# A change to a kernel

A Trainium2 kernel in Tile. Each change is traced through the code before it is run; then its result is given, and at the end why.

## The inputs

From the reference program:

~~~python
D_MODEL = 1024
BATCH = 1
SEQ = 2048
DEPTH = 1
DEC_BATCH = 8
DEC_SEQ = 4
PAST_LEN = 8192
PAGE_SIZE = 128
HEAD_DIM = 64
N_ATT_HEADS = 8
ATT_WIDTH = N_ATT_HEADS * HEAD_DIM
ATT_SCALE = HEAD_DIM ** -0.5
DILATED_GROUPS = ((128, 1), (512, 4), (2048, 16))
WINDOW_MAX = 2048
BAND_BLOCK = 128
ROPE_THETA = 10000.0
N_RET_HEADS = 4
RET_QK_DIM = 64
RET_V_DIM = 128
RET_QK_WIDTH = N_RET_HEADS * RET_QK_DIM
RET_V_WIDTH = N_RET_HEADS * RET_V_DIM
RET_CHUNK = 128
MIX_WIDTH = RET_V_WIDTH + ATT_WIDTH
IN_WIDTHS = (RET_QK_WIDTH, RET_QK_WIDTH, RET_V_WIDTH, RET_V_WIDTH, ATT_WIDTH, ATT_WIDTH, ATT_WIDTH)
IN_WIDTH = 2 * RET_QK_WIDTH + 2 * RET_V_WIDTH + 3 * ATT_WIDTH
D_FF = -(-8 * D_MODEL // (3 * 256)) * 256
N_MOD = 6
EPS = 1e-6
kernel_name = 'hymba_retention_dilated_attn_step'
_drawn_inputs = setup_inputs
def setup_inputs(seed: int = 0) -> dict:
    key = jax.random.key(seed)
    ks = jax.random.split(key, 18)
    buf = min(WINDOW_MAX, PAST_LEN)
    def nrm(k, shape, scale):
        return jax.random.normal(k, shape, jnp.float32) * scale
    return {
        'x_prompt': nrm(ks[0], (BATCH, SEQ, D_MODEL), 1.0),
        'x_sample': nrm(ks[1], (DEC_BATCH, DEC_SEQ, D_MODEL), 1.0),
        'cache_attn_k': nrm(ks[2], (DEPTH, DEC_BATCH, buf, N_ATT_HEADS, HEAD_DIM), 1.0),
        'cache_attn_v': nrm(ks[3], (DEPTH, DEC_BATCH, buf, N_ATT_HEADS, HEAD_DIM), 1.0),
        'state_ret': nrm(ks[4], (DEPTH, DEC_BATCH, N_RET_HEADS, RET_QK_DIM, RET_V_DIM), 1.0),
        'c_prompt': nrm(ks[5], (BATCH, D_MODEL), 1.0),
        'c_sample': nrm(ks[6], (DEC_BATCH, D_MODEL), 1.0),
        'w_ada': nrm(ks[7], (DEPTH, D_MODEL, N_MOD * D_MODEL), 0.5 * D_MODEL ** -0.5),
        'b_ada': nrm(ks[8], (DEPTH, N_MOD * D_MODEL), 0.02),
        'norm1_g': 1.0 + nrm(ks[9], (DEPTH, D_MODEL), 0.02),
        'w_in': nrm(ks[10], (DEPTH, D_MODEL, IN_WIDTH), D_MODEL ** -0.5),
        'w_out': nrm(ks[11], (DEPTH, MIX_WIDTH, D_MODEL), MIX_WIDTH ** -0.5),
        'norm2_g': 1.0 + nrm(ks[12], (DEPTH, D_MODEL), 0.02),
        'w_gate': nrm(ks[13], (DEPTH, D_MODEL, D_FF), D_MODEL ** -0.5),
        'w_up': nrm(ks[14], (DEPTH, D_MODEL, D_FF), D_MODEL ** -0.5),
        'w_down': nrm(ks[15], (DEPTH, D_FF, D_MODEL), D_FF ** -0.5),
        'final_g': 1.0 + nrm(ks[16], (D_MODEL,), 0.02),
    }
def setup_inputs(seed=0):
    import zlib
    import numpy as np
    out = dict(_drawn_inputs(seed))
    spreads = {}
    factors = {'cache_attn_k': 2.982, 'norm2_g': 8.0, 'final_g': 2.853}
    for name, (base, spread) in spreads.items():
        noise = np.random.default_rng([zlib.crc32(name.encode()), seed]).standard_normal(out[name].shape)
        drawn = base * np.exp(spread * noise) if base else spread * noise
        out[name] = jnp.asarray(drawn.astype(out[name].dtype))
    for name, factor in factors.items():
        out[name] = (out[name] * factor).astype(out[name].dtype)
    return out
~~~

## The kernel

This version passes the check below. Parts that the changes do not touch are left out, as marked.

~~~python
from contextlib import ExitStack
import concourse.bass as bass
import concourse.tile as tile
from concourse import mybir
from concourse._compat import with_exitstack
F32 = mybir.dt.float32
F32R = mybir.dt.float32r
AF = mybir.ActivationFunctionType
ALU = mybir.AluOpType
PSUM = bass.MemoryType.PSUM
DRAM = bass.MemoryType.DRAM
T, DM, NS, NB, NT4 = 2048, 1024, 32, 8, 4
HD, NAH, NRH, RV = 64, 8, 4, 128
# ... lines 14 to 21 left out
def _constants():
# ... lines 23 to 25 left out
    c["ident"] = np.eye(128, dtype=f)
# ... lines 27 to 31 left out
    def rot(pos):
        out = np.zeros((len(pos), 2, 3, 2, 32), f)
        for i, fr in enumerate((rfreq, afreq)):
            ang = pos.astype(f)[:, None] * fr[None, :]
            co, si = np.cos(ang.astype(np.float64)).astype(f), np.sin(ang.astype(np.float64)).astype(f)
            for v, s in enumerate((f(1.0), f(0.125))):
# ... lines 38 to 81 left out
def hybrid_step(ctx: ExitStack, tc: tile.TileContext, i: dict, o: dict):
# ... lines 83 to 91 left out
    def later(dst, src):
        stores[1].append((dst, src))
# ... lines 94 to 101 left out
    def group(side):
        ps = []
        def pools(name, bufs, space=None):
            uid[0] += 1
            kw = {} if space is None else {"space": space}
            ps.append(tc.alloc_tile_pool(name=f"{name}{uid[0]}", bufs=bufs, side=side, reuse_waits="tile", **kw))
            return ps[-1]
        def close():
            while ps:
                ps.pop().release()
        return pools, close
    const = ctx.enter_context(tc.tile_pool(name="const", bufs=1))
# ... lines 114 to 116 left out
    d_v = dram.tile([T, NAH, 128], F32R, name="d_v")
# ... lines 118 to 121 left out
    d_mx = [dram.tile([2, T], F32, name=f"d_mx{h}") for h in range(NAH)]
    d_den = [dram.tile([2, T], F32, name=f"d_den{h}") for h in range(NAH)]
    d_nm = [dram.tile([2, T], F32R, name=f"d_nm{h}") for h in range(NAH)]
    d_x1s = dram.tile([NS, DM], F32, name="d_x1s")
    d_zs = dram.tile([NS, 3072], F32, name="d_zs")
    ident = const.tile([128, 128], F32, name="ident")
    identr = const.tile([128, 128], F32R, name="identr")
    nhalf = const.tile([128, 4], F32, name="nhalf")
    zero = const.tile([128, 64], F32, name="zero")
# ... lines 131 to 135 left out
    def rstd_of(dst, ssum, n, tmp):
        dve.tensor_scalar(tmp, ssum, 1.0 / n, EPS, ALU.mult, ALU.add)
        w = dst.shape[-1]
        pool.tensor_tensor(dst, tmp, nhalf[0:dst.shape[0], 0:w], ALU.pow)
    def rotate(dst, src, tab, kind, tmp_pool, np_, name):
# ... lines 141 to 157 left out
        pool.tensor_tensor(dst, t1, t2, ALU.add)
    def split_cond(cs2):
        act.copy(cs2.rearrange("p k c -> p (k c)"), zero[:, 0:1].to_broadcast([128, 336]))
        act.copy(cs2[:, :, 0:9], csT)
        dve.tensor_tensor(cs2[:, :, 32:41], csT, f32(cs2[:, :, 0:9]), ALU.subtract)
    def ada_put(seg, half, v):
# ... lines 164 to 167 left out
        else:
            g = ng[which][:, ks].rearrange("p (k o) -> p k o", o=1)
            dve.scalar_tensor_tensor(modA[which][:, ks], v, 1.0, g.to_broadcast([128, 4, 9]), ALU.add, ALU.mult)
    def phase_in(after):
        P, close_late = group("left")
        hT = P("hT", 8)
        one = P("one", 1)
        zp = P("zp", 3)
        wh1 = P("whl1", 1)
        psz = P("psz", 4, PSUM)
        P, close_weights = group("left")
        wh0 = P("whl0", 1)
        wraw = P("wraw", 3)
        P, close_early = group("left")
# ... lines 182 to 190 left out
        pst = P("pst", 4, PSUM)
        rots = one.tile([NS, 2, 3, 2, 32], F32, name="rots")
        cin = xp.tile([128, DM], F32, tag="x", name="cin")[0:9]
        hsT = one.tile([128, 8, 64], F32R, name="hsT")
        cs2 = zhp.tile([128, 512], F32R, tag="zhi", name="cs2a")[:, 0:336].rearrange("p (k c) -> p k c", c=42)
        bada = []
        def load_bada(n):
            t = zp.tile([128, 512], F32, tag="z", name="bada")[0:9]
            dma(t, i["b_ada"][:, n * 512:(n + 1) * 512].to_broadcast([9, 512]))
            bada.append(t)
# ... lines 201 to 206 left out
        dma(ident, i["k_ident"])
        adar, ahl = [], [wh1.tile([128, 8, 512], F32R, tag=f"w{a}", name=f"ahl{a}") for a in range(2)]
        def ada_load():
# ... lines 210 to 212 left out
            adar.append(t)
# ... lines 214 to 223 left out
        dve.memset(zero, 0.0)
        dve.tensor_copy(identr, ident)
# ... lines 226 to 262 left out
        def ada_sum(n):
            ps, m = ADA[n], bada[n]
            dve.tensor_tensor(m, ps[32:41, :], m, ALU.add)
            dve.tensor_tensor(m, ps[0:9, :], m, ALU.add)
        def ada_T(n):
            pt = ADA["T", n] = psz.tile([128, 512], F32, tag="z", name="adaT")
            for k in range(4):
                pe.transpose(pt[:, 9 * k:9 * k + 9], bada[n][:, k * 128:(k + 1) * 128], ident[0:9, 0:9])
        def ada_end(n):
            ada_put(n // 2, n % 2, ADA["T", n][:, 0:36].rearrange("p (k c) -> p k c", c=9))
        def sumsq(x, key, np_):
# ... lines 274 to 276 left out
            pool.tensor_scalar(s3[:, 1:2], s3[:, 0:1], 1.0 / DM, EPS, ALU.mult, ALU.add)
# ... lines 278 to 283 left out
        def norm_t(t):
            xn = xns.pop(t)
            pts = []
            for g in range(2):
                pt = pst.tile([128, 512], F32, tag="T", name="xT")
                for k in range(4):
                    pe.transpose(pt[:, k * 128:(k + 1) * 128], xn[:, (4 * g + k) * 128:(4 * g + k + 1) * 128], ident)
                pts.append(pt)
            return t, pts
        def norm_m(t, pts, shared=False):
            h = tp.tile([128, 8, 128], F32, tag="h", name="h")
            for k in range(8):
# ... lines 296 to 298 left out
                else:
                    dve.tensor_scalar(h[:, k], v, a, b, ALU.mult, ALU.add)
# ... lines 301 to 316 left out
        def xs_b():
# ... lines 318 to 320 left out
            for k in range(8):
                pe.transpose(pt[:, k * 32:(k + 1) * 32], xsn[:, k * 128:(k + 1) * 128], ident[0:NS, 0:NS])
            t = tp.tile([128, 8, 128], F32, tag="h", name="hs")
            tv = t[:, 0:2, :].rearrange("p a (b t) -> p (a b) t", t=4).rearrange("p (k b) t -> p k b t", k=8)
            for b in range(NB):
# ... lines 326 to 328 left out
                dve.tensor_tensor(tv[:, :, b], tv[:, :, b], b_, ALU.add)
# ... lines 330 to 338 left out
        def qk_T(t, which, hi, lo):
            for a, s in enumerate((hi, lo)):
# ... lines 341 to 393 left out
        def sample_chunk(c, j):
            hi, lo = whls[j]
            ps = psz.tile([128, 512], F32, tag="z", name="zsps")
            for w_i, w in enumerate((hi, lo)):
# ... lines 398 to 402 left out
            dve.tensor_tensor(s, ps[0:32, :], s, ALU.add)
# ... lines 404 to 413 left out
        for k in range(8):
            pe.transpose(pcv[:, k, :], cin[:, k * 128:(k + 1) * 128], ident[0:9, 0:9])
# ... lines 416 to 418 left out
        for a in range(2):
            vst.append(one.tile([128, NAH, 128], F32R, name=f"vst{a}"))
        first = []
        ML = 2
        for x in range(19 + ML):
# ... lines 424 to 435 left out
            if 0 <= n < 4:
                for y, f in enumerate((ada_sum, ada_T, ada_end)):
# ... lines 438 to 451 left out
            elif x == 11:
                first.append(norm_t(0))
            elif x == 13:
                first.append(norm_t(1))
# ... lines 456 to 471 left out
        for j, (hf, c) in enumerate(jobs):
# ... lines 473 to 478 left out
            for s in range(8):
# ... lines 480 to 517 left out
                if e:
                    pend.append(e)
# ... lines 520 to 525 left out
    def attention(after):
# ... lines 527 to 529 left out
        P, close_right = group("right")
# ... lines 531 to 533 left out
        pS = P("apS", 3, PSUM)
# ... lines 535 to 538 left out
        H = {}
        def load_qk(h):
            d = H[h] = {}
# ... lines 542 to 562 left out
        for b in range(4):
            for j in range(2):
                groups.append([unit(4, b, 2 * j + e) for e in range(2)])
            for j in range(2):
                groups.append([unit(1, 4 * b + 2 * j + e) for e in range(2)])
        NG = len(groups)
        def row_max(h, gi):
            d = H[h]
            ps = pS.tile([128, 512], F32, tag="s", name="aS")
            off = 0
            todo = []
            for step, t0, prev, _, _, mc in groups[gi]:
                n = 256 if prev else 128
                s = ps[:, off:off + n]
                off += n
                k0 = t0 - 128 * step if prev else t0
                kc = slice(k0, k0 + (n - 1) * step + 1, step)
                qc = slice(t0, t0 + 127 * step + 1, step)
                pe.matmul(s, d["qh"][:, qc], d["ks"][:, kc], start=True, stop=False)
                pe.matmul(s, d["ql"][0:64, qc], d["k2"][0:64, kc], start=False, stop=True)
                todo.append((s, n, mc, off))
            junk = jk.tile([128, 512], F32, tag="j", name="junk")
            for s, n, mc, off in todo:
                dve.tensor_tensor_reduce(out=junk[:, off - n:off], in0=s, in1=mask[:, 256 - n:256], scale=1.0, scalar=-3.0e38,
                                         op0=ALU.add, op1=ALU.max, accum_out=d["m"][:, mc:mc + 1])
        def stats1(h):
            d = H[h]
            m = d["m"]
            pt = pS.tile([128, 512], F32, tag="s", name="mT")
            pe.transpose(pt[0:16, 0:128], m[:, 0:16], ident)
            mt = mp.tile([16, 128], F32, tag="mt", name="mt")
            dve.tensor_copy(mt, pt[0:16, 0:128])
            d["mt"] = mt
        def stats1w(h):
            d = H[h]
            dma(d_mx[h][1].rearrange("(b p r) -> p b r", b=4, r=4), d["m"][:, 16:32].rearrange("p (b r) -> p b r", r=4))
            dma(d_mx[h][0].rearrange("(b p) -> b p", p=128), d["mt"])
        def stats1r(h):
            r = H[h]["r"] = mp.tile([128, 2, 16], F32, tag="r", name="mr")
            dma(r, d_mx[h].rearrange("s (p j) -> p s j", j=16))
        def stats2(h):
            d = H[h]
            r = d["r"]
            dve.tensor_tensor(r[:, 0], r[:, 0], r[:, 1], ALU.max)
            dve.tensor_tensor(r[:, 0], r[:, 0], d["m"][:, 32:48], ALU.max)
            n = mp.tile([128, 2, 16], F32R, tag="n", name="mn")
            dve.tensor_scalar(n[:, 0], r[:, 0], -1.0, None, ALU.mult)
            dve.scalar_tensor_tensor(n[:, 1], r[:, 0], -1.0, f32(n[:, 0]), ALU.mult, ALU.subtract)
            d["n"] = n
        def stats2w(h):
            dma(d_nm[h].rearrange("s (p j) -> p s j", j=16), H[h]["n"])
        def stats2r(h):
            dma(H[h]["ql"][64:66], d_nm[h])
        def weights(h, gi):
            d = H[h]
            ps = pB.tile([128, 512], F32, tag="b", name="aB")
            off = 0
            ns = [256 if u[3] else 128 for u in groups[gi]]
            mk = maskr[:, 1 if groups[gi][0][0] == 1 else 0]
            if len(set(ns)) == 1:
                m_ = mk[:, 0:ns[0]].rearrange("p (o n) -> p o n", o=1).to_broadcast([128, len(ns), ns[0]])
                pe.matmul(ps[:, 0:sum(ns)].rearrange("p (o n) -> p o n", o=len(ns)), identr, m_, start=True, stop=False)
            else:
                pe.matmul(ps[:, 0:384], identr, mk, start=True, stop=False)
            for x, (step, t0, _, nxt, kt, _) in enumerate(groups[gi]):
                n = ns[x]
                s = ps[:, off:off + n]
                off += n
                kc = slice(t0, t0 + 127 * step + 1, step)
                q1, q2 = d["qh"], d["ql"][0:66]
                if step == 1:
                    s = s.rearrange("p (e r i) -> p e r i", r=4, i=32)
                    q1, q2 = (a[:, t0:t0 + n].rearrange("p (e i r) -> p e r i", r=4, i=32) for a in (q1, q2))
                else:
                    q1, q2 = (a[:, t0:t0 + (n - 1) * step + 1:step] for a in (q1, q2))
                pe.matmul(s, d["ks"][:, kc], q1, start=False, stop=False)
                pe.matmul(s, d["k2"][0:66, kc], q2, start=False, stop=(x == len(ns) - 1))
            p = pp.tile([128, 512], F32, tag="p", name="p")
            hi = ptp.tile([128, 512], F32R, tag="ph", name="ph")
            lo = ptp.tile([128, 512], F32R, tag="pl", name="pl")
            act.activation(p[:, 0:off], ps[:, 0:off], AF.Exp)
            act.copy(hi[:, 0:off], p[:, 0:off])
# ... lines 645 to 650 stand in the diff
                d["y"] = yp.tile([66, T], F32, tag="y", name="y")
            bank = (gi - 4) // 4
            if gi < 4:
                ACC["d"] = pA.tile([128, 512], F32, tag="A", name="acc")
            todo = []
            off = 0
            for j, (step, t0, _, nxt, kt, _) in enumerate(groups[gi]):
                n = 256 if nxt else 128
                for e in range(n // 128):
                    q0 = t0 + 128 * step * e
                    cs = slice(off + 128 * e, off + 128 * e + 128)
                    if step == 16:
                        todo.append(("d", slice(128 * j, 128 * j + 128), step, kt, cs))
                    else:
                        todo.append((q0 // 512, q0 % 512 // (128 if step == 1 else 1), step, kt, cs))
                off += n
            for x, (b, oc, step, kt, cs) in enumerate(todo):
                v = {16: v16, 1: v1s[h % 2], 4: v4s[h % 2]}[step]
                if b not in ACC:
                    ACC[b] = pA.tile([128, 512], F32, tag="A", name="acc")
                    first = True
                else:
                    first = x == 0 and gi < 4
                left = [y for y in todo[x + 1:] if y[0] == b]
                last = not left and (b == "d" or (gi - 4) % 4 == 3 and b == bank)
                if step == 16:
                    o_ = ACC[b][:, oc]
                elif step == 4:
                    o_ = ACC[b][:, 128 * oc:128 * oc + 128]
                else:
                    o_ = ACC[b].rearrange("p (r w i) -> p w r i", r=4, w=4)[:, oc]
                ph, pl = hi[:, cs], lo[:, cs]
                if step == 1:
                    ph, pl = (a.rearrange("p (r i) -> p r i", r=4) for a in (ph, pl))
                pe.matmul(o_[0:66], v[:, kt, 64:130], ph, start=first, stop=False)
                pe.matmul(o_[0:64], v[:, kt, 0:64], ph, start=False, stop=False)
                pe.matmul(o_[0:66], v[:, kt, 64:130], pl, start=False, stop=last)
            if gi < 4:
                ov = d["y"].rearrange("p (u r) -> p r u", r=16)[:, 4 * gi:4 * gi + 4]
                act.copy(ov, ACC.pop("d")[0:66].rearrange("p (r u) -> p r u", r=4))
            elif (gi - 4) % 4 == 3:
# ... lines 692 to 699 stand in the diff
            dma(d_den[h][0:1, :], H[h]["y"][64:65, :])
        def den1r(h):
            t = H[h]["dn"] = fin.tile([128, 16], F32, tag="dn", name="dn")
            dma(t, d_den[h][0].rearrange("(p n) -> p n", n=16))
        def den2(h):
            t = H[h]["dn"]
            dve.reciprocal(t, t)
        def den2w(h):
            dma(d_den[h][1].rearrange("(p n) -> p n", n=16), H[h]["dn"])
        def den2r(h):
            load_rb(h, 0)
            load_rb(h, 1)
        def load_rb(h, q):
            rb = H[h]["rb", q] = rbp.tile([64, 512], F32, tag="rb", name="rb")
            dma(rb, d_den[h][1:2, 512 * q:512 * q + 512].to_broadcast([64, 512]))
        def finish(h, bank):
            s = slice(512 * bank, 512 * bank + 512)
            if bank < 2:
                load_rb(h, bank + 2)
            rb = H[h]["rb", bank]
            dve.tensor_tensor(rb, H[h]["y"][0:64, s], rb, ALU.mult)
# ... lines 721 to 732 stand in the diff
            dve.tensor_scalar(t[64:66], zero[64:66, 0:1].to_broadcast([2, T]), 1.0, None, ALU.add)
        def add_set():
            P, close = group("right")
            closes.append(close)
            p = P("aset", 1)
            sets.append([p.tile([128, T], F32R, name=f"{n}{len(sets)}") for n in names])
            ones(sets[-1][3])
        closes = []
        dma(mask, i["k_mask"])
        junk = jk.tile([128, 512], F32, tag="j", name="junk")[:, 0:256]
        dma(junk, i["k_maskt"])
        load_qk(0)
        for a in range(2):
            v = junk if a == 0 else junk.rearrange("p (e i r) -> p e r i", r=4, i=32)
            w = maskr[:, a, 0:256]
            act.copy(w if a == 0 else w.rearrange("p (e r i) -> p e r i", r=4, i=32), v)
            act.copy(maskr[:, a, 256:384], f32(maskr[:, a, 0:128]))
        ones(sets[0][3])
        def early(h):
            for x in range(10):
                row_max(h, 2 * x)
                row_max(h, 2 * x + 1)
                yield
            for f in (stats1, stats1w, None, stats1r, None, stats2, stats2w, None, stats2r):
                if f:
                    f(h)
                yield
        WAIT = 7
        C1 = 25
        for _ in range(WAIT):
            yield
        calls = WAIT
        for _ in early(0):
            calls += 1
            if calls == 17:
                add_set()
                load_qk(1)
            yield
        ahead = early(1)
        while calls < 32:
            calls += 1
            if calls >= C1:
                next(ahead)
            yield
        P, close_low = group("left")
        yp = P("ay", 2)
        fin = P("afin", 3)
        rbp = P("arb", 4)
        P, close_left = group("left")
# ... lines 782 to 796 stand in the diff
        load_v(0)
        add_set()
        A0, AN = -7, 16
# ... lines 800 to 806 stand in the diff
                q.append(weights(h, s))
                if s == 0 and h + 2 < NAH:
                    load_qk(h + 2)
            next(ahead, None)
            for ha in range(2, NAH):
                sa = n - (ha - 1) * NG - A0
                if 0 <= sa < AN:
                    for gi in range(NG * sa // AN, NG * (sa + 1) // AN):
                        row_max(ha, gi)
                for x, f in enumerate((stats1, stats1w, None, stats1r, None, stats2, stats2w, None, stats2r)):
                    if f and sa == AN + x:
                        f(ha)
            for f in due.pop(n, []):
                f()
            if q and (len(q) > LAG or h == NAH):
# ... lines 822 to 828 stand in the diff
                        if x:
                            due.setdefault(n + x, []).append(lambda h=a[0], g=g: g(h))
                        else:
                            g(a[0])
                    for b in range(4):
                        due.setdefault(n + fin0 + b, []).append(lambda h=a[0], b=b: finish(h, b))
                if a[1] == 3 and a[0] + 1 < NAH:
                    load_v16(a[0] + 1)
                if a[1] == NG - 1 and a[0] + 2 < NAH:
                    load_v(a[0] + 2)
                if a[0] == 0 and a[1] == 4:
                    load_v(1)
            if n == NAH * NG - 1:
# ... lines 842 to 851 stand in the diff
    def mixing(after, R):
        P, close_right = group("right")
        one = P("mo", 1)
        zin = P("mz", 4)
        wk = P("mw", 2)
        smr = P("ms", 4)
        arp = P("mar", 4)
        ahl = P("mah", 2)
        amod = P("mam", 2)
        P, close_banks = group("right")
        pR = P("mpR", 2, PSUM)
        pS = P("mpS", 2, PSUM)
        cs2 = one.tile([128, 8, 42], F32R, name="cs2")
        intra = one.tile([128, 4, 128], F32, name="intra")
        xit = one.tile([128, 4, 128], F32, name="xit")
        xz = one.tile([128, 4], F32, name="xz")
        rs = one.tile([128, 2, 128], F32, name="rstate")
        qpad = [one.tile([128, 4, 128], F32, name=f"qpad{a}") for a in range(2)]
        qxpad = [one.tile([128, 4, 128], F32, name=f"qxpad{a}") for a in range(3)]
        S = {}
        def r0_(c):
            z = zin.tile([128, 1536], F32, tag="z", name="rz")
            dma(z, d_r[c * 128:(c + 1) * 128, :])
            S[c] = {"z": z}
        def rk(c):
            d = S[c]
            kz = d["kz"] = wk.tile([128, 256], F32, tag="kz", name="kz")
            pool.tensor_tensor(kz.rearrange("p (h d) -> p h d", d=64), d["z"][:, 256:512].rearrange("p (h d) -> p h d", d=64),
                               xz.rearrange("p (h o) -> p h o", o=1).to_broadcast([128, 4, 64]), ALU.mult)
        def r1(c):
            d = S[c]
            z = d["z"]
            pt = pT.tile([128, 512], F32, tag="T", name="rT")
            for k in range(4):
                pe.transpose(pt[:, k * 128:(k + 1) * 128], z[:, k * 128:(k + 1) * 128], ident)
            kT = d["kT"] = wk.tile([128, 2, 128], F32, tag="kT", name="kT")
            v = pt[:, 0:256].rearrange("p (k n) -> p k n", k=2)
            es = [slice(64 * e, 64 * e + 64) for e in range(2)]
            for e in range(2):
                act.copy(qpad[c % 2][es[e], e::2], v[es[e]])
            act.copy(kT, pt[:, 256:512].rearrange("p (k n) -> p k n", k=2))
            if c:
                for e in range(2):
                    dve.tensor_tensor(qxpad[c % 3][es[e], e::2], v[es[e]], xit[es[e], e::2], ALU.mult)
        def r2(c):
            d = S[c]
            sc = pR.tile([128, 4, 128], F32, tag="r", name="rsc")
            for h in range(4):
                pe.matmul(sc[:, h], d["kT"][:, h // 2, :], qpad[c % 2][:, h], start=(h == 0), stop=(h == 3))
            ss = d["sc"] = wk.tile([128, 4, 128], F32, tag="sc", name="sc")
            dve.tensor_tensor(ss, sc, intra, ALU.mult)
        def r3(c):
            d = S[c]
            z = d["z"]
            op = pR.tile([128, 4, 128], F32, tag="r", name="rop")
            for h in range(4):
                pe.matmul(op[:, h], d["sc"][:, h], z[:, 512 + h * 128:640 + h * 128], start=(h == 0), stop=(c == 0 and h == 3))
                if c:
                    pe.matmul(op[:, h], qxpad[c % 3][:, h], rs[:, h // 2, :], start=False, stop=(h == 3))
            up = pR.tile([128, 2, 256], F32, tag="r", name="rup")
            for pr in range(2):
                pe.matmul(up[:, pr], d["kz"][:, pr * 128:(pr + 1) * 128], z[:, 512 + pr * 256:768 + pr * 256], start=(pr == 0),
                          stop=(pr == 1))
            st4 = smr.tile([128, 3, 4], F32, tag="st4", name="st4")
            y = d["y"] = wk.tile([128, 4, 128], F32, tag="y", name="ry")
            for h in range(4):
                act.activation(y[:, h], op[:, h], AF.Square, accum_out=st4[:, 0, h:h + 1])
            pool.tensor_scalar(st4[:, 1], st4[:, 0], 1.0 / RV, EPS, ALU.mult, ALU.add)
            pool.tensor_tensor(st4[:, 2], st4[:, 1], nhalf, ALU.pow)
            for h in range(4):
                pr, off = h // 2, 64 * (h % 2)
                r = rs[off:off + 64, pr, :]
                u = up[off:off + 64, pr, off * 2:off * 2 + 128]
                if c:
                    dve.scalar_tensor_tensor(r, r, _gpow(h, 128), u, ALU.mult, ALU.add)
                else:
                    dve.tensor_copy(r, u)
            d["o"] = op, st4
        def r3n(c):
            d = S[c]
# ... lines 932 to 936 left out
        def r4(c):
            d = S.pop(c)
            pt = pT.tile([128, 512], F32, tag="T", name="ryT")
            for h in range(4):
                pe.transpose(pt[:, h * 128:(h + 1) * 128], d["y"][:, h], ident)
# ... lines 942 to 946 left out
        araw, A = [], {}
        def ada_load():
            if apieces:
# ... lines 950 to 952 left out
                if q == 0:
                    b = A[n] = amod.tile([9, 512], F32, tag="b", name="ab")
                    dma(b, i["b_ada"][:, n * 512:(n + 1) * 512].to_broadcast([9, 512]))
                araw.append((n, q, t))
        def ada_split():
            if araw:
# ... lines 959 to 964 left out
                A.setdefault("q", []).append((n, q, hi, lo))
        def ada_mm():
            if not A.get("q"):
                return
            n, q, hi, lo = A["q"].pop(0)
            if q == 0:
                A["ps"] = pD.tile([128, 512], F32, tag="d", name="adaps")
            ps = A["ps"]
# ... lines 973 to 975 left out
            if q == 3:
                m = amod.tile([9, 512], F32, tag="m", name="am")
                dve.tensor_tensor(m, ps[32:41, :], A.pop(n), ALU.add)
                dve.tensor_tensor(m, ps[0:9, :], m, ALU.add)
                if n // 2 in (2, 5):
                    later(d_g[:, n // 6, 512 * (n % 2):512 * (n % 2) + 512], m)
                else:
                    A["T"] = (n, m)
        def ada_T():
            if "T" not in A:
                return
            n, m = A.pop("T")
            pt = pT.tile([128, 512], F32, tag="T", name="adaT")
            v = pt[:, 0:36].rearrange("p (k c) -> p k c", c=9)
            for k in range(4):
                pe.transpose(v[:, k, :], m[:, k * 128:(k + 1) * 128], ident[0:9, 0:9])
            ada_put(n // 2, n % 2, v)
        def sa1():
            pt = pT.tile([128, 512], F32, tag="T", name="sqT")
            for k in range(4):
                pe.transpose(pt[:, k * 32:k * 32 + 32], zs[:, 1536 + k * 128:1664 + k * 128], ident[0:32, 0:32])
                pe.transpose(pt[:, 128 + k * 32:160 + k * 32], zs[:, 2048 + k * 128:2176 + k * 128], ident[0:32, 0:32])
# ... lines 998 to 1010 left out
        def sr2():
            pt = pT.tile([128, 512], F32, tag="T", name="srT")
            for k in range(4):
                pe.transpose(pt[:, k * 32:k * 32 + 32], zs[:, k * 128:k * 128 + 128], ident[0:32, 0:32])
            for k in range(2):
                pe.transpose(pt[:, 128 + k * 32:160 + k * 32], qx[:, k * 128:k * 128 + 128], ident[0:32, 0:32])
# ... lines 1017 to 1039 left out
        def sr5():
# ... lines 1041 to 1044 left out
            pool.tensor_scalar(st4s[:, 1], st4s[:, 0], 1.0 / RV, EPS, ALU.mult, ALU.add)
# ... lines 1046 to 1053 left out
        def sr6():
            pt = pT.tile([128, 512], F32, tag="T", name="syT")
            for h in range(4):
                pe.transpose(pt[:, h * 32:h * 32 + 32], ys[:, h * 128:(h + 1) * 128], ident[0:32, 0:32])
# ... lines 1058 to 1065 left out
        def su(b):
# ... lines 1067 to 1071 left out
            for h in range(4):
                pr, off = h // 2, 64 * (h % 2)
                r = st0[off:off + 64, b, pr, :]
                dve.scalar_tensor_tensor(r, r, _gpow(h, 4), pu[off:off + 64, pr * 256 + 2 * off:pr * 256 + 2 * off + 128], ALU.mult,
                                         ALU.add)
# ... lines 1077 to 1093 left out
        def k_T(x):
            k = raw.pop(("k", x))
            pt = pT.tile([128, 512], F32, tag="T", name="skT")
            for j in range(4):
                pe.transpose(pt[:, j * 128:(j + 1) * 128], k[:, j * 128:(j + 1) * 128], ident)
# ... lines 1099 to 1104 left out
        def scores(x):
# ... lines 1106 to 1109 left out
            if n in (0, 4):
                B[b]["ps"] = pS.tile([128, 512], F32, tag="s", name="sps")
# ... lines 1112 to 1114 left out
            if n == 6:
                parts.append((kn[0], kn[1], slice(4 * b, 4 * b + 4), slice(384, 388)))
            for y, (h_, l_, ks, os) in enumerate(parts):
                for j in range(4):
                    q = qb[:, j, b].rearrange("p a x -> p (a x)")
                    for a, ka in enumerate((h_, l_)):
                        pe.matmul(ps[0:64, os], q, ka[:, j, ks], start=(n in (0, 4) and y == 0 and j == 0 and a == 0),
                                  stop=(n in (3, 6) and y == len(parts) - 1 and j == 3 and a == 1))
            if n in (3, 6):
# ... lines 1124 to 1126 left out
                dve.tensor_tensor(S_, ps[32:64, 0:w], smask[:, 512 * hf:512 * hf + w], ALU.add)
                dve.tensor_tensor_reduce(out=S_, in0=ps[0:32, 0:w], in1=S_, scale=1.0, scalar=-3.0e38, op0=ALU.add,
                                         op1=ALU.max, accum_out=d["m"][:, hf:hf + 1])
            if n == 6:
# ... lines 1131 to 1134 left out
                dve.reciprocal(m[:, 3:4], m[:, 2:3])
        def weights_T(b):
            S_ = B[b]["S"]
            pt = pT.tile([128, 512], F32, tag="T", name="sPT")
            for n in range(7):
                pe.transpose(pt[:, n * 32:n * 32 + 32], S_[:, n * 128:n * 128 + 128], ident[0:32, 0:32])
            pe.transpose(pt[0:4, 224:256], S_[:, 896:900], ident[0:32, 0:32])
# ... lines 1142 to 1162 left out
        def values(x):
# ... lines 1164 to 1168 left out
            for a, v in enumerate(VH.pop(x)):
                pe.matmul(po[0:64], d["PT"][:, n, :], v, start=(n == 0 and a == 0), stop=False)
            if n == 6:
                for a, v in enumerate(VH.pop(("n", b))):
# ... lines 1173 to 1175 left out
                dve.tensor_tensor(t, po[0:32], t, ALU.add)
# ... lines 1177 to 1206 left out
        P, close_pd = group("left")
        pT = P("mpT", 2, PSUM)
        pO = P("mpO", 1, PSUM)
        pD = P("mpD", 1, PSUM)
# ... lines 1211 to 1216 left out
        def ret(t):
# ... lines 1218 to 1220 left out
            elif p == 1:
                if 0 <= k - 3 < 16:
                    r4(k - 3)
# ... lines 1224 to 1238 left out
        for s in range(-RLEAD, NP + VL + 2 + VD):
# ... lines 1240 to 1242 left out
            if s == 0:
                P, close_low = group("left")
# ... lines 1245 to 1252 left out
                P, close_sr = group("right")
# ... lines 1254 to 1279 left out
                zb = zero[:, 0:1].to_broadcast([128, 1024])
# ... lines 1281 to 1325 left out
            if s == S_OUT:
                assert not (araw or A.get("q") or "T" in A or side or S)
# ... lines 1328 to 1337 left out
    def phase_out(R, ff):
        P, close_right = group("right")
        one = P("oo", 1)
# ... lines 1341 to 1345 left out
        P, close_w = group("right")
# ... lines 1347 to 1350 left out
        g1 = one.tile([128, DM], F32, name="g1b")
# ... lines 1352 to 1404 left out
        def stage1e(t):
# ... lines 1406 to 1410 left out
            for c, ps in enumerate(pss):
                cs = slice(c * 512, c * 512 + 512)
                dve.tensor_tensor(x1[:, cs], ps, g1[:, cs], ALU.mult)
                dve.tensor_tensor(x1[:, cs], x1[:, cs], x[:, cs], ALU.add)
                act.activation(xn[:, cs], x1[:, cs], AF.Square, accum_out=s3[:, c:c + 1])
            later(d_x1[t * 128:(t + 1) * 128, :], x1)
            pool.tensor_tensor(s3[:, 0:1], s3[:, 0:1], s3[:, 1:2], ALU.add)
            pool.tensor_scalar(s3[:, 2:3], s3[:, 0:1], 1.0 / DM, EPS, ALU.mult, ALU.add)
            pool.tensor_tensor(s3[:, 3:4], s3[:, 2:3], nhalf[:, 0:1], ALU.pow)
            dve.tensor_scalar(xn, x1, s3[:, 3:4], None, ALU.mult)
        def stage2(t):
            xn = Xn.pop(t)
            h = h_p.tile([128, 8, 128], F32, tag="h", name="oh")
            for g in range(2):
                pt = R["b"].tile([128, 512], F32, tag="b", name="oT")
                for k in range(4):
                    pe.transpose(pt[:, k * 128:(k + 1) * 128], xn[:, (4 * g + k) * 128:(4 * g + k + 1) * 128], ident)
                for k in range(4):
# ... lines 1429 to 1432 left out
                    else:
                        dve.tensor_scalar(h[:, kk], v, modA[1][:, kk, 0:1], modB[1][:, kk, 0:1], ALU.mult, ALU.add)
# ... lines 1435 to 1440 left out
            for g in range(2):
# ... lines 1442 to 1445 left out
                for a, s in enumerate((hh, hl)):
# ... lines 1447 to 1458 left out
        def sample1():
            SM["ps"] = []
            for c in range(2):
                cs = slice(c * 512, c * 512 + 512)
                ps = R["b"].tile([128, 512], F32, tag="b", name="ozs")
                SM["ps"].append(ps)
# ... lines 1465 to 1467 left out
        def sample1e():
            x1s, xn = SM["x1"], SM["xn"] = half("g0", "x1s"), half("g1", "oxns")
            s3 = SM["s3"] = smo.tile([128, 5], F32, tag="s3s", name="os3s")[0:NS]
            for c, ps in enumerate(SM["ps"]):
                x = x1s[c]
                act.copy(x, ps[32:64])
                dve.tensor_tensor(x, ps[0:32], x, ALU.add)
                dve.tensor_tensor(x, x, SM["g"][c], ALU.mult)
                dve.tensor_tensor(x, x, SM["xs"][c], ALU.add)
                act.activation(xn[c], x, AF.Square, accum_out=s3[:, c:c + 1])
                later(d_x1s[:, c * 512:c * 512 + 512], x)
            pool.tensor_tensor(s3[:, 2:3], s3[:, 0:1], s3[:, 1:2], ALU.add)
            pool.tensor_scalar(s3[:, 3:4], s3[:, 2:3], 1.0 / DM, EPS, ALU.mult, ALU.add)
# ... lines 1481 to 1484 left out
        def sample2():
# ... lines 1486 to 1488 left out
            for k in range(8):
                pe.transpose(pt[:, k * 32:(k + 1) * 32], xn[k // 4][:, k % 4 * 128:k % 4 * 128 + 128], ident[0:NS, 0:NS])
# ... lines 1491 to 1493 left out
            for b in range(NB):
                dve.tensor_tensor(tv[:, :, b], v[:, :, b], modA[1][:, :, 1 + b:2 + b].to_broadcast([128, 8, 4]), ALU.mult)
                dve.tensor_tensor(tv[:, :, b], tv[:, :, b], modB[1][:, :, 1 + b:2 + b].to_broadcast([128, 8, 4]), ALU.add)
            act.copy(hh, t)
            dve.tensor_tensor(hl, t, f32(hh), ALU.subtract)
            for a, s in enumerate((hh, hl)):
# ... lines 1500 to 1504 left out
        P, close_a = group("right")
        R["a"] = P("opz", 4, PSUM)
        for x, _ in enumerate(stage1(order[0])):
# ... lines 1508 to 1520 left out
        P, close_b = group("left")
        R["b"] = P("opt", 4, PSUM)
# ... lines 1523 to 1525 left out
        R["h2"] = [[h2p.tile([128, 8, n], F32R, name=f"h2{c}{a}") for a in range(2)] for c, n in enumerate((288, 384, 384))]
        R["close"] = [close_b, close_a]
        for n in range(1, 16):
            tick()
            if n > 1:
                for q, _ in enumerate(stage1(order[n])):
# ... lines 1532 to 1558 left out
    def phase_ff(R):
# ... lines 1560 to 1606 left out
        P, close_low = group("left")
        one = P("fo", 1)
# ... lines 1609 to 1614 left out
        g2 = one.tile([128, DM], F32, name="g2b")
        fg = one.tile([128, DM], F32, name="fgb")
# ... lines 1617 to 1626 left out
        def gate_up(n, c):
# ... lines 1628 to 1636 left out
            for ww in GU[0]:
# ... lines 1638 to 1644 left out
                pss.append(ps)
# ... lines 1646 to 1659 left out
        P, close_right = group("right")
        accp = P("facc", 1)
        accs = [accp.tile([128, DM], F32, name=f"acc{t}") for t in range(8)]
        acs = one.tile([64, DM], F32, name="accs")
        def down(ns, t, c, raw=False):
# ... lines 1665 to 1667 left out
            if t == 8:
                for q, n in enumerate(ns):
# ... lines 1670 to 1673 left out
            else:
                tt = slice(t * 128, t * 128 + 128)
                for q, n in enumerate(ns):
# ... lines 1677 to 1685 left out
            else:
                dve.tensor_tensor(acc, ps, acc, ALU.add)
        X = {"as": one.tile([NS, DM], F32, name="fas")}
# ... lines 1689 to 1691 left out
        def pre_load(hf, t):
# ... lines 1693 to 1695 left out
            else:
                dma(x[0:NS], d_x1s)
                g = X["g2s"] = one.tile([NS, DM], F32, name="g2s")
                for b in range(NB):
                    dma(g[4 * b:4 * b + 4, :], d_g[1 + b:2 + b, 1, :].to_broadcast([4, DM]))
        def pre(hf, t):
# ... lines 1702 to 1704 left out
            else:
                a, g, np_ = X["as"], X["g2s"], NS
                act.copy(a, acs[32:64])
                dve.tensor_tensor(a, acs[0:32], a, ALU.add)
            dve.tensor_tensor(a, a, g, ALU.mult)
            pool.tensor_tensor(a, a, x[0:np_], ALU.add)
        def last_sum(ns, hf, t):
# ... lines 1712 to 1715 left out
            elif t < 8:
# ... lines 1717 to 1719 left out
                (dve if t == 7 else pool).tensor_tensor(accs[t], accs[t], x, ALU.add)
            else:
                x = x[0:NS]
                for c in range(2):
# ... lines 1724 to 1726 left out
                    dve.tensor_tensor(x[:, cs], ps[0:32], x[:, cs], ALU.add)
                dve.tensor_tensor(x, x, X["g2s"], ALU.mult)
                pool.tensor_tensor(X["as"], X["as"], x, ALU.add)
        def fin_rms(hf, t):
# ... lines 1731 to 1735 left out
            pool.tensor_scalar(s3[:, 1:2], s3[:, 0:1], 1.0 / DM, EPS, ALU.mult, ALU.add)
# ... lines 1737 to 1749 left out
        def fin_step(ns, hf, t):
# ... lines 1751 to 1754 left out
            if t is not None:
                last_sum(ns, hf, t)
                fq.append((hf, t))
            elif fq:
                fq.append(None)
# ... lines 1760 to 1846 left out
~~~

## The check

Each version is built for the chip and then run in the instruction-level simulator with its race detector on. The run must end, and the outputs must be finite and agree with the reference within bounds. A version can fail by a data race, a semaphore race, a deadlock, NaN or inf, wrong values, a read of memory that it has not written, or a refusal by the build. The simulator fills memory that was never written with NaN and refuses most reads of bytes that still belong to an earlier tile. Tile gives a tile its slot at its first write; tiles of one tag take their slots in the order in which the code first writes them, while other ready work may be reordered; a deadlock over slots is found when the kernel is built.

## Change 1, to the kernel above

~~~diff
--- before.py
+++ after.py
@@ -645,6 +645,7 @@
             (dve if gi in DV[h] else pool).tensor_tensor(lo[:, 0:off], p[:, 0:off], f32(hi[:, 0:off]), ALU.subtract)
             return h, gi, hi, lo
         ACC = {}
+        H["p"] = pS
         def values(h, gi, hi, lo):
             d = H[h]
             if gi == 0:
@@ -692,8 +693,6 @@
                 s = slice(512 * bank, 512 * bank + 512)
                 y = d["y"][:, s].rearrange("p (i r) -> p r i", r=4)
                 dve.tensor_tensor(y, ACC.pop(bank)[0:66].rearrange("p (r i) -> p r i", r=4), y, ALU.add)
-                if h == NAH - 1:
-                    dve.reciprocal(d["y"][64:65, s], d["y"][64:65, s])
                 return h, bank
             return None
         def den1(h):
@@ -721,12 +720,23 @@
             later(d_mix[512 + h * 64:576 + h * 64, s], H[h].pop(("rb", bank)))
             if bank == 3:
                 H.pop(h)
-        def finish_last(bank):
+        def last1(bank):
+            y = H[NAH - 1]["y"]
+            ps = H["p"].tile([128, 512], F32, tag="s", name="dnT")
+            for j in range(4):
+                c = 512 * bank + 128 * j
+                pe.matmul(ps[:, j:j + 1], y[64:65, c:c + 128], one[64:65, 0:1], start=(j == 0), stop=(j == 3))
+            r = fin.tile([128, 4], F32, tag="r4", name="r4")
+            dve.reciprocal(r, ps[:, 0:4])
+            dg = H["dg", bank] = dgp.tile([128, 4, 128], F32, tag="dg", name="dg")
+            for j in range(4):
+                dve.tensor_scalar(dg[:, j], ident, r[:, j:j + 1], None, ALU.mult)
+        def last2(bank):
             s = slice(512 * bank, 512 * bank + 512)
             y = H[NAH - 1]["y"]
-            ps = pA.tile([128, 512], F32, tag="A", name="spr")
-            pe.matmul(ps[0:64], one[64:65], y[64:65, s], start=True, stop=True)
-            rb = rbp.tile([64, 512], F32, tag="rb", name="rb")
+            ps = H["p"].tile([128, 512], F32, tag="s", name="spr")
+            pe.matmul(ps[0:64], one, H.pop(("dg", bank)).rearrange("p j n -> p (j n)"), start=True, stop=True)
+            rb = rlp.tile([64, 512], F32, tag="rl", name="rl")
             dve.tensor_tensor(rb, y[0:64, s], ps[0:64], ALU.mult)
             later(d_mix[512 + 64 * (NAH - 1):, s], rb)
         def ones(t):
@@ -782,15 +792,17 @@
         lo1 = P("alo", 1)
         pp = P("ap", 3)
         ptp = P("apt", 5)
+        dgp = P("adg", 1)
+        rlp = P("arl", 2)
         pA = P("apA", 3, PSUM)
-        one = lo1.tile([65, 64], F32, name="one")
+        one = lo1.tile([128, 64], F32, name="one")
         v16 = lo1.tile([128, 16, 130], F32R, name="v16")
         v1s = [lo1.tile([128, 16, 130], F32R, name=f"v1{a}") for a in range(2)]
         v4s = [lo1.tile([128, 16, 130], F32R, name=f"v4{a}") for a in range(2)]
         P, close_pb = group("right")
         pB = P("apB", 2, PSUM)
         closes.append(close_pb)
-        pool.tensor_scalar(one[64:65], zero[64:65], 1.0, None, ALU.add)
+        pool.tensor_scalar(one, zero, 1.0, None, ALU.add)
         for t in [v16] + v1s + v4s:
             pool.tensor_scalar(t[:, :, 128:130], zero[:, 0:32].rearrange("p (b d) -> p b d", d=2), 1.0, None, ALU.add)
         load_v16(0)
@@ -800,7 +812,7 @@
         q, due = [], {}
         AFTER = (1, 3, 5, 6, 8), 10
         last = NAH * NG + LAG - 1
-        for n in range(last + 5):
+        for n in range(last + 6):
             tick()
             h, s = divmod(n, NG)
             if 0 <= h < NAH:
@@ -822,7 +834,8 @@
                 a = q.pop(0)
                 f = values(*a)
                 if f and f[0] == NAH - 1:
-                    due.setdefault(n + 1, []).append(lambda b=f[1]: finish_last(b))
+                    for x, g in enumerate((last1, last2)):
+                        due.setdefault(n + 1 + x, []).append(lambda b=f[1], g=g: g(b))
                 elif f and f[1] == 3:
                     den, fin0 = AFTER
                     for x, g in zip(den, (den1, den1r, den2, den2w, den2r)):
@@ -842,10 +855,13 @@
                 while closes:
                     closes.pop()()
                 close_right()
+                P, close_n = group("left")
+                H["p"] = P("apN", 1, PSUM)
                 next(after)
-            if n == last + 1:
+            if n == last + 2:
+                close_n()
                 close_left()
-            if n > last + 1:
+            if n > last + 2:
                 next(after)
         settle()
         close_low()
~~~

### Trace

1. Hunks in the diff's order.
- `H["p"] = pS`: a string key in `H`, naming the three-bank right-hand PSUM pool.
- `values`: the in-place `dve.reciprocal` on row 64 of `y` is removed for head 7.
- `finish_last` becomes `last1` (four K=1 matmuls into `ps[:, j:j+1]`, a `[128,4]` reciprocal in `fin` under tag `r4`, and `dg` `[128,4,128]`) and `last2` (one matmul into `ps[0:64]`, a product in `rlp` under tag `rl`, and a `later` store).
- New SBUF pools `adg` (1 buffer) and `arl` (2 buffers) in the group that `close_left` closes; `one` grows to `[128, 64]`.
- The loop gains one trip, and `due` gets n+1 and n+2.
- At n == 159 a left group with `apN` (1 bank) opens; `close_n` and `close_left` run at `last + 2`.

2. Is the arithmetic still right? Row 64 of `y` holds the denominator, since `v[:, kt, 64:130]` carries ones in columns 128:130. `last1` puts column 512·bank+128j+p of that row on partition p, column j. After the reciprocal, `dg[p,j,n] = ident[p,n]·r[p,j]`. With `one` all ones over 128 partitions, `last2` sums over p and gives r[n,j] at column 128j+n on 64 partitions. The product with `y[0:64, s]` is therefore y/den. The old reciprocal served only the old `finish_last`, so removing it leaves no double inversion.

3. Do four groups in one bank destroy each other? `start=(j == 0)` clears the bank's bits once. The Trainium skill's PSUM page states that a later matmul overwrites where the bit is clear; j = 1, 2, 3 hit distinct columns whose bits the first matmul did not set. All four columns come out as plain products.

4. Operand legality. `y[64:65, ...]` and `one[64:65, 0:1]` both start at partition 64, K=1, M=128, N=1. In `last2` lhsT is `[128,64]` and rhs `[128,512]`, F32, with one bank of output. The reciprocal reads PSUM on VectorE. `dg` and `r` are SBUF tiles starting at partition 0. `pool.tensor_scalar(one, zero, ...)` reads `zero` `[128,64]`, of the same shape and in SBUF, before any `last1`. Nothing illegal appears.

5. Loop by hand. `groups` holds the step-16 groups (gi < 4) plus 4·(2+2) = 16, so NG = 20 and NAH·NG = 160. `last = 160 + LAG - 1`. Entry k is popped at n = k + LAG. Head 7 ends its banks at entries 147, 151, 155 and 159, the last at n = `last`. `last1(3)` then runs at `last+1` and `last2(3)` at `last+2`. `due.pop(n)` runs before the close in the same trip, so the PSUM tiles of `last2(3)` are created before `close_n()`. Trips reach `last+5`; `next(after)` runs at `last+3`, `+4` and `+5`, three times as before.

6. Is `pS` used after closing? `close_right()` and the new `H["p"]` sit at the end of n = 159; any `due` call at 159 or earlier sees `pS` open, and any at 160 or later sees `apN`. Both functions look up `H["p"]` when they run. Row maxima for head 7 end when n − 120 + 7 reaches 16, at n = 129, so `pS` has no other late traffic.

7. PSUM count. Before 159: 3 (`apS`) + 2 (`apB`) + 3 (`apA`) = 8. After: `apA` 3 + `apN` 1 + `mpR` 2 + `mpS` 2 = 8. After `close_n` and `close_left`: 4 freed for `mpT` 2, `mpO` 1, `mpD` 1. It fits, and the release order `apN` before `apA` is last-in first-out.

8. Can single slots lock up? Banks come four trips apart; within a bank, `last1` writes its `ps`, reads it for the reciprocal, and `last2` comes a trip later. `dg` with one slot is written in `last1(b)`, read in `last2(b)`, then rewritten four trips later. No cycle forms.

9. SBUF. Growth is 2048 + 2·2048 = 6144 bytes plus the small `r4` slots; `one` keeps its 256 bytes per partition. Visible left tiles come to about 99,600 bytes (`ay` 16384, `arb` 8192, `alo` 41856, `ap` 6144, `apt` 20480, new 6144, `afin` small). If `names` has four entries, three sets hold 98,304. The constants and several right pools are left out, so the total cannot be formed; the visible sum stays under about 208 KiB.

10. When is the `rl` tile read? `later` only does `stores[1].append((dst, src))`; the DMA is issued by a later flush, in lines left out, with `tick()` at the top of a trip or `settle()` after the loop. The old product tile lived in `rbp`, a pool of the `close_low` group, and `close_low()` stands after `settle()`, so every queued store was issued before release. The new tile lives in `rlp`, a pool of the `close_left` group. For bank 3, `last2(3)` queues its store at `last+2`, and the same trip runs `close_n()` and `close_left()` with no `tick()` between. `close()` only does `ps.pop().release()`. The read of `rl` is therefore traced no earlier than `last+3`, after its pool is gone.

11. Banks 0 to 2 are queued at least four trips earlier, so several `tick()` calls precede the close, and the two `rl` slots recycle. For bank 3 the printed lines show no settle that closes the gap. Whether released bytes are overwritten first is less clear: the printed left pools opened by `after` next are PSUM only, and lines 1211 to 1216 are left out.

12. Weighing. The arithmetic, PSUM budget and slot order close. The remaining fault is on every schedule: a DMA traced on a tile of a released pool. That is first met while the kernel is being traced, so a builder refusal is the likeliest form; stale or overwritten bytes would be the other. If late accesses to a released tile are accepted and tracked, the version would pass. The forecast is a refusal by the build, held with moderate confidence.

Verdict before the run: the build refuses it (chance of passing: 45 in 100).

### Result

The version passed the check.

## Why change 1 passed

A near version deadlocked:

~~~text
DeadlockException: Deadlock detected!
Tile rb_10916 (needed by I-10917, InstDMACopy from kernel.py::90) is waiting for a slot of tag 'rb' (without tag= or offset=, a tile's tag is its name) of pool 'arb25' (bufs=4); all of that tag's slots are held by rb_10819, rb_10821, rb_10885, rb_10890.
If the tiles on a line above must be live at the same time, raise bufs= for their tag or give some of them another tag.
  line 1854, in kernel: with tile.TileContext(nc) as tc:
~~~

From that version to this one:

~~~diff
--- before.py
+++ after.py
@@ -646,4 +646,5 @@
             return h, gi, hi, lo
         ACC = {}
+        H["p"] = pS
         def values(h, gi, hi, lo):
             d = H[h]
@@ -722,5 +723,5 @@
         def last1(bank):
             y = H[NAH - 1]["y"]
-            ps = pA.tile([128, 512], F32, tag="A", name="dnT")
+            ps = H["p"].tile([128, 512], F32, tag="s", name="dnT")
             for j in range(4):
                 c = 512 * bank + 128 * j
@@ -734,7 +735,7 @@
             s = slice(512 * bank, 512 * bank + 512)
             y = H[NAH - 1]["y"]
-            ps = pA.tile([128, 512], F32, tag="A", name="spr")
+            ps = H["p"].tile([128, 512], F32, tag="s", name="spr")
             pe.matmul(ps[0:64], one, H.pop(("dg", bank)).rearrange("p j n -> p (j n)"), start=True, stop=True)
-            rb = rbp.tile([64, 512], F32, tag="rb", name="rb")
+            rb = rlp.tile([64, 512], F32, tag="rl", name="rl")
             dve.tensor_tensor(rb, y[0:64, s], ps[0:64], ALU.mult)
             later(d_mix[512 + 64 * (NAH - 1):, s], rb)
@@ -793,4 +794,5 @@
         ptp = P("apt", 5)
         dgp = P("adg", 1)
+        rlp = P("arl", 2)
         pA = P("apA", 3, PSUM)
         one = lo1.tile([128, 64], F32, name="one")
@@ -854,6 +856,9 @@
                     closes.pop()()
                 close_right()
+                P, close_n = group("left")
+                H["p"] = P("apN", 1, PSUM)
                 next(after)
             if n == last + 2:
+                close_n()
                 close_left()
             if n > last + 2:
~~~

The easiest place to break is the pool holding the product of `last2`. `rb = rlp.tile([64, 512], F32, tag="rl", name="rl")` keeps it out of `rbp`, whose four `rb` slots head 6 needs in the same trips.

Head 6 ends at n = 139+LAG, so `load_rb(6, 0)` and `load_rb(6, 1)` run at 147+LAG, and `finish` runs from 149+LAG, loading quarter 2 then and quarter 3 one trip later. Head 7's `last2(0)` also runs at 149+LAG. With `rbp`, five tiles meet four slots.

That matches the near version's message: a `rb` tile needed by an `InstDMACopy`, with all four slots held. The needed tile is likely quarter 3, and the holders quarters 0, 1, 2 and the product; the message does not name them. Stores are queued by `later`, so a slot frees only once its store, traced later, is done; the flush is not printed.

The old `finish_last` also used `rb`, but at 148+LAG. Its store was queued a trip earlier, which likely freed a slot in time.

`arl` has two slots for products four trips apart. The message shows only that all four slots are held; that a slot is held until every accessor of its tile is done is how Tile releases a tile.

On a chip. No chip run of this version is shown, and a pass in the simulator leaves that open.

The trace in hindsight. Step 12 went wrong, built on step 10: "a DMA traced on a tile of a released pool", taken as a likely builder refusal. It was assumed that `ps.pop().release()` forbids a queued store. The printed code makes the pools with `reuse_waits="tile"`, which points to per-tile waits, and the run passed, so a store queued before the release was accepted or handled; which of these is not shown. No printed check refuses it.

Step 8 asked about single slots but never why the product left `rbp`. Placing `finish(6, b)` at 149+LAG to 152+LAG beside `last2(0)` at 149+LAG would have shown the four-slot conflict that `rlp` removes.

Step 6 is off by one: row maxima of head 7 end at n = 128, and at n = 129 `stats1` takes the `mT` tile from `pS`. Its conclusion stands.

The second suspicion, of overwritten bytes, did not show in the passing run.

To carry over. When a change delays by a trip work that borrows slots of a shared tag, list every tile of that tag live in those trips, including those held by queued stores, and count them against `bufs`.
